# A change to a kernel

A Trainium2 kernel in raw Bass. Each change is traced through the code before it is run; then its result is given, and at the end why.

## The inputs

From the reference program:

~~~python
D_MODEL = 1024
BATCH = 1
SEQ = 2048
DEPTH = 1
DEC_BATCH = 8
DEC_SEQ = 8
PAST_LEN = 4096
PAGE_SIZE = 128
GLA_HEADS = 8
GLA_DK = 32
GLA_DV = 64
GLA_LOW_RANK = 16
GLA_GATE_NORM = 16.0
GLA_CHUNK = 64
SWA_HEADS = 8
SWA_KV_HEADS = 2
SWA_DIM = 64
WINDOW = 128
SWA_BLOCK = 128
MIX_WIDTH = GLA_HEADS * GLA_DV + SWA_HEADS * SWA_DIM
D_FF = -(-8 * D_MODEL // (3 * 256)) * 256
PLE_DIM = 256
EPS = 1e-6
IN_SPLITS = (GLA_HEADS * GLA_DK, GLA_HEADS * GLA_DK, GLA_HEADS * GLA_DV, GLA_HEADS * GLA_DV,
             GLA_LOW_RANK, SWA_HEADS * SWA_DIM, SWA_KV_HEADS * SWA_DIM, SWA_KV_HEADS * SWA_DIM)
D_IN = sum(IN_SPLITS)
kernel_name = "hymba_gla_swa_sink_alibi_decode_step"
_drawn_inputs = setup_inputs
def setup_inputs(seed: int = 0) -> dict:
    key = jax.random.key(seed)
    ks = jax.random.split(key, 24)
    f32 = jnp.float32
    def nrm(k, shape, scale):
        return jax.random.normal(k, shape, f32) * scale
    def gain(k, n):
        return 1.0 + 0.05 * jax.random.normal(k, (DEPTH, n), f32)
    w_buf = min(WINDOW, PAST_LEN)
    return {
        "x_prompt": nrm(ks[0], (BATCH, SEQ, D_MODEL), 1.0),
        "x_sample": nrm(ks[1], (DEC_BATCH, DEC_SEQ, D_MODEL), 1.0),
        "p_prompt": nrm(ks[2], (DEPTH, BATCH, SEQ, PLE_DIM), 1.0),
        "p_sample": nrm(ks[3], (DEPTH, DEC_BATCH, DEC_SEQ, PLE_DIM), 1.0),
        "state_gla": nrm(ks[4], (DEPTH, DEC_BATCH, GLA_HEADS, GLA_DK, GLA_DV), 0.5),
        "cache_swa_k": nrm(ks[5], (DEPTH, DEC_BATCH, w_buf, SWA_KV_HEADS, SWA_DIM), 1.0),
        "cache_swa_v": nrm(ks[6], (DEPTH, DEC_BATCH, w_buf, SWA_KV_HEADS, SWA_DIM), 1.0),
        "w_pre_mix": gain(ks[7], D_MODEL),
        "w_in": nrm(ks[8], (DEPTH, D_MODEL, D_IN), D_MODEL ** -0.5),
        "gla_gate_up": nrm(ks[9], (DEPTH, GLA_LOW_RANK, GLA_HEADS * GLA_DK), GLA_LOW_RANK ** -0.5),
        "gla_gate_b": nrm(ks[10], (DEPTH, GLA_HEADS * GLA_DK), 0.1),
        "gla_norm_w": gain(ks[11], GLA_DV),
        "swa_sinks": nrm(ks[12], (DEPTH, SWA_HEADS), 1.0),
        "w_out": nrm(ks[13], (DEPTH, MIX_WIDTH, D_MODEL), MIX_WIDTH ** -0.5),
        "w_post_mix": gain(ks[14], D_MODEL),
        "w_pre_ffn": gain(ks[15], D_MODEL),
        "w_gate": nrm(ks[16], (DEPTH, D_MODEL, D_FF), D_MODEL ** -0.5),
        "w_up": nrm(ks[17], (DEPTH, D_MODEL, D_FF), D_MODEL ** -0.5),
        "w_down": nrm(ks[18], (DEPTH, D_FF, D_MODEL), D_FF ** -0.5),
        "w_post_ffn": gain(ks[19], D_MODEL),
        "w_ple_gate": nrm(ks[20], (DEPTH, D_MODEL, D_MODEL), D_MODEL ** -0.5),
        "w_ple_proj": nrm(ks[21], (DEPTH, PLE_DIM, D_MODEL), PLE_DIM ** -0.5),
    }
def setup_inputs(seed=0):
    import zlib
    import numpy as np
    out = dict(_drawn_inputs(seed))
    spreads = {}
    factors = {'swa_sinks': 2.744}
    for name, (base, spread) in spreads.items():
        noise = np.random.default_rng([zlib.crc32(name.encode()), seed]).standard_normal(out[name].shape)
        drawn = base * np.exp(spread * noise) if base else spread * noise
        out[name] = __import__('jax').numpy.asarray(drawn.astype(out[name].dtype))
    for name, factor in factors.items():
        out[name] = (out[name] * factor).astype(out[name].dtype)
    return out
~~~

## The kernel

This version passes the check below. Parts that the changes do not touch are left out, as marked.

~~~python
from contextlib import ExitStack
import numpy as np
import concourse.bass as bass
from concourse import mybir
f32 = mybir.dt.float32
f32r = mybir.dt.float32r
u32 = mybir.dt.uint32
ACT = mybir.ActivationFunctionType
ALU = mybir.AluOpType
AX = mybir.AxisListType
P = 128
D_MODEL, SEQ, DEC_BATCH, DEC_SEQ, PLE_DIM, D_FF = 1024, 2048, 8, 8, 256, 2816
HEADS, DK, DV, LOW_RANK, KV_HEADS, SWA_DIM, WINDOW = 8, 32, 64, 16, 2, 64, 128
GATE_NORM, EPS = 16.0, 1e-6
CHUNKS = 4
LR_COLS, LR_SETS = 32, 4
PT = SEQ // CHUNKS
TILES = PT // P
NT = CHUNKS * TILES
DB = 2
NS = DEC_BATCH // DB
DT = DB * DEC_SEQ
SAMPLE = DEC_BATCH * DEC_SEQ
WIDE = PT + SAMPLE
HW = WIDE // 2
KM = D_MODEL // P
# ... lines 27 to 34 left out
ZQ, ZK, ZV, ZSQ, ZSK, ZSV, ZG, ZN = 0, 2, 4, 8, 12, 13, 14, 16
# ... lines 36 to 40 left out
def width(c):
    return WIDE if wide(c) else PT
# ... lines 43 to 45 left out
        self.kind, self.c, self.w, self.groups = kind, c, w, groups
# ... lines 47 to 73 left out
N_W = W_PLE + len(PLE_ORDER)
# ... lines 75 to 101 left out
UNITS, FIRST, BOUNDS = [], {}, {}
for _ph in PHASES:
    FIRST[_ph] = len(UNITS)
    UNITS += phase_units(*_ph)
# ... lines 106 to 114 stand in the diff
NG = G0[-1]
GROUP = {(_u.kind, _u.c, _m) + ((_u.groups[0][1][0][0] // 4,) if _u.kind == "dn" else ()): G0[_n] + _i
         for _n, _u in enumerate(UNITS) for _i, (_m, _) in enumerate(_u.groups)}
def done(n):
    return G0[n + 1]
def phase_done(kind, c):
    return G0[BOUNDS[(kind, c)][1]]
# ... lines 122 to 130 left out
for _n, _u in enumerate(UNITS):
    _b = 0
    for _i, (_m, _ks) in enumerate(_u.groups):
        _b += len(_ks)
        _at = PART0[_n] + (_b * PARTS[_n] - 1) // 8 + 1
        EVICT[_at].append((_n, _i))
    if _u.kind == "u":
        _f = _u.groups[0][0]
        _wait = 0
        if _f % 4 == 0 and _f:
            _wait = sum(1 for x in FFN if x[0] == "dn" and x[1] == _f // 4 - 1)
# ... lines 142 to 147 stand in the diff
for _n in range(NU):
    _free = [0, 1] if any(RAW[max(_n - 1, 0):_n + 5]) else [0, 1, 2]
    _s = min(_free, key=lambda s: -1 if _last[s] is None else _last[s])
    SLOT.append(_s)
    BEFORE.append(_last[_s])
    _last[_s] = _n
RAW_IN = [sum(1 for _m in range(_n + 1) if RAW[_m] and SLOT[_m] == SLOT[_n]) for _n in range(NU)]
STORES = RAW_IN
CACHED_IN = [sum(1 for _m in range(_n + 1) if not RAW[_m] and SLOT[_m] == SLOT[_n]) for _n in range(NU)]
FIRST_USE = {}
for _n, _u in enumerate(UNITS):
    FIRST_USE.setdefault(_u.w, _n)
LOADS = [[] for _ in range(NU)]
for _n in range(2, NU):
# ... lines 162 to 166 left out
    else:
        _at = max(_n - 3, 0 if BEFORE[_n] is None else BEFORE[_n] + 1)
        if SLOT[_n] == 2:
            _at = max(_at, max(m for m in range(_n) if RAW[m]))
        assert _at <= _n - 1
    LOADS[max(_at, 0)].append(_n)
NORMS = ["X0", "X1", "X2", "M0", "F0", "P0", "M1", "X3", "F1", "P1", "M2", "F2", "P2", "M3", "F3", "P3"]
# ... lines 174 to 179 stand in the diff
    p = part_of(kind, c, i)
    assert p <= NPART
    BESIDE[p].append(step)
def norm_steps(kind, c, name, sq, mean, nm, per=2, sp=None):
# ... lines 184 to 191 stand in the diff
        if sp is True:
            beside(kind, c, nm + i // per, "sp", name, ks)
# ... lines 194 to 196 left out
    norm_steps(kind, c, name, None, 11, 14, sp=True)
# ... lines 198 to 200 left out
def tile_steps(kind, c, first, stride, tiles, gap=14):
    last = 0
    for i, t in enumerate(tiles):
        n = 16 if t < NT else 10
        off = gap * min(i, TILES) + 8 * max(0, i - TILES)
        for s in range(n):
            last = first + int((off + s) * stride)
            beside(kind, c, last, "tile", t, s)
    return last
def chunk_tiles(c):
# ... lines 211 to 217 stand in the diff
def gate_steps(kind, c, first, of):
    for s in range(9):
# ... lines 220 to 298 left out
        self.sem, self.a, self.b = sem, a, b
# ... lines 300 to 303 left out
def build(nc, A, O):
    ctx = ExitStack()
    with ctx:
        def sb(name, shape, dt=f32):
            return ctx.enter_context(nc.sbuf_tensor(name, shape, dt))
        def sem(name):
            return ctx.enter_context(nc.semaphore(name))
        wh = [sb(f"wh{s}", [P, KM * P], f32r) for s in range(2)]
        wl = [sb(f"wl{s}", [P, KM * P], f32r) for s in range(2)]
# ... lines 313 to 320 stand in the diff
        lev_mask = sb("lev_mask", [P, LEVELS, P // 2], u32)
        keep = sb("keep", [P, WIDE])
        dist = sb("dist", [P, 2, 2, P])
        bias_dec = sb("bias_dec", [P, P + DT])
        sinks = sb("sinks", [P, HEADS])
# ... lines 326 to 332 stand in the diff
        Sd = sb("Sd", [P, DB, 2, 4 * DV])
# ... lines 334 to 351 left out
        def put(region, offset, name, shape, dt=f32, over=0):
            n = int(np.prod(shape[1:])) * 4
            assert offset + n <= SZ[region] + over, (name, offset + n, SZ[region])
            return nc.alloc_sbuf_tensor_at(name, shape, dt, offset=start[region] + offset)
# ... lines 356 to 409 left out
        scd = put("R", sc_at, "scd", [P, P + DT])
        ptd = put("R", sc_at + 1024, "ptd", [P, 2 * P])
        ktok2 = put("R", sc_at + 4096, "ktok2", [P, DB, 2 * P])
        assert r.used <= 2 * w_
        h = Scratch()
        HP = [PT, SAMPLE]
# ... lines 416 to 423 stand in the diff
        ogd = [nc.dram_tensor(f"ogd{c}", [P, 4, width(c)], f32).ap() for c in range(CHUNKS)]
        whd = nc.dram_tensor("whd", [N_W, P, KM * P], f32).ap()
        wld = nc.dram_tensor("wld", [N_W, P, KM * P], f32).ap()
        hd = [nc.dram_tensor(f"hd{c}", [P, KM, width(c)], f32).ap() for c in range(CHUNKS)]
# ... lines 428 to 431 left out
        def banks(b, c, part=slice(0, P)):
            return ps[part, b:b + 2, 0:HW] if wide(c) else ps[part, b, :]
        def halves(c):
            return [(i, slice(i * HW, i * HW + HW)) for i in range(2)] if wide(c) else [(0, slice(0, PT))]
# ... lines 436 to 479 left out
        def key_bank(hf, g):
            return ps[:, g, :] if hf else ps[:, 4 + 2 * g, :]
        def update_at(t, b, q):
            n = 2 * DV * b + DV * q
            return ps[:, 2 if t < NT else 6, n:n + DV]
        def lane(ap, n):
            return ap.rearrange("p (n a) -> p n a", a=1)
        first_in, consts_in, consts_set = sem("first_in"), sem("consts_in"), sem("consts_set")
# ... lines 488 to 494 stand in the diff
        x_in = [sem(f"x_in{k}") for k in range(KM)]
# ... lines 496 to 498 left out
        g_out = [sem(f"g_out{q}") for q in range(2)]
# ... lines 500 to 505 stand in the diff
        a_sig, a_gh, v_gl = sem("a_sig"), sem("a_gh"), sem("v_gl")
# ... lines 507 to 509 left out
        h_sq, h_tanh, h_mean, h_guess, h_gg, h_newt, h_o = (sem("h_sq"), sem("h_tanh"), sem("h_mean"), sem("h_guess"),
# ... lines 511 to 548 left out
        def sq_at(name, k):
            return NORMS.index(name) * KM + k + 1
        def ss_at(name, k):
            return NORMS.index(name) * (KM - 1) + k
# ... lines 553 to 573 left out
        H_O = {c: 4 * (max(i for i, x in enumerate(H_ORD) if x[0] == c) + 1) for c in range(CHUNKS)}
        SPLIT_FREE = {"X0": 0, "X1": 0, "O0": phase_done("z", 1), "X2": phase_done("z", 0), "F0": phase_done("out", 0),
                      "O1": GROUP[("u", 0, KF - 1)] + 1, "P0": phase_done("z", 2), "X3": phase_done("ple", 0),
                      "F1": phase_done("out", 1), "O2": GROUP[("u", 1, KF - 1)] + 1, "P1": phase_done("z", 3),
# ... lines 578 to 584 stand in the diff
                 (pair_mask[:], A["pair_mask"]),
                 (lev_mask[:, :, :], A["lev_mask"]), (keep[:], A["keep"]),
# ... lines 587 to 590 left out
        def _(sp):
            def load_weights(n):
                s, before = SLOT[n], BEFORE[n]
                if RAW[n]:
# ... lines 595 to 600 left out
                    sp.dma_start(w_raw[s][:], A["w"][UNITS[n].w, :, :]).then_inc(w_in[s], 16)
                    return
                if before is not None:
                    sp.wait_ge(gd, done(before))
                    if RAW[before]:
                        sp.wait_ge(w_out[s], 32 * STORES[before])
                if s == 2:
                    split = [m for m in range(n) if RAW[m]][-1]
# ... lines 609 to 616 stand in the diff
                sp.dma_start(whd[UNITS[n].w, :, :], wh[s][:].bitcast(f32)).then_inc(w_out[s], 16)
                sp.wait_ge(w_lod, RAW_NO[n] + 1)
                sp.dma_start(wld[UNITS[n].w, :, :], wl[s][:].bitcast(f32)).then_inc(w_out[s], 16)
# ... lines 620 to 676 left out
            def evict(n, i):
                u = UNITS[n]
                m, g = u.groups[i][0], G0[n] + i
                if u.kind == "z":
                    src = zst[m % 4]
                    sp.wait_ge(*evicted(g))
                    if m >= ZG:
                        sp.dma_start(ogd[u.c][:, m - ZG, :], src[:, 0:width(u.c)]).then_inc(z_out[m % 4], 16)
                        return
                    sp.dma_start(zd[:, m, u.c * PT:(u.c + 1) * PT], src[:, 0:PT]).then_inc(z_out[m % 4], 16)
                    if wide(u.c):
                        sp.dma_start(zds[:, m, :], src[:, PT:WIDE]).then_inc(z_out[m % 4], 16)
# ... lines 689 to 726 left out
            def step(what, *a):
# ... lines 728 to 745 left out
                elif what == "gate" and a[1] in (6, 8):
# ... lines 747 to 749 left out
                    sp.dma_start(zd[:, ZG + q, c * PT:(c + 1) * PT], ga[q][:, 0:PT]).then_inc(g_out[q], 16)
                    if wide(c):
                        sp.dma_start(zds[:, ZG + q, :], ga[q][:, PT:WIDE]).then_inc(g_out[q], 16)
                elif what == "nm" and a[0][0] == "M":
                    name, ks = a
                    c = int(name[1])
                    for k in ks:
                        sp.wait_ge(v_res, add_at(name, k))
                        sp.dma_start(hd[c][:, k, :], mixO[:, k, 0:width(c)]).then_inc(h_out[k], 16)
# ... lines 759 to 799 left out
        def _(gp):
# ... lines 801 to 887 left out
            gp.wait_ge(consts_set, N_SET)
# ... lines 889 to 894 left out
        def _(act):
# ... lines 896 to 902 left out
            def split(n):
# ... lines 904 to 909 left out
                A_(wh[s][:], w_raw[s][:], ACT.Copy).then_inc(w_hi, 1)
            def evict(n, i):
# ... lines 912 to 916 left out
                if u.kind == "z":
# ... lines 918 to 920 left out
                    A_(flat(zst[m % 4][:, 0:width(c)], c), acc(g, c), ACT.Copy, scale=scale).then_inc(ev[g % 2], 1)
                elif u.kind == "out":
                    A_(flat(mixO[:, m, 0:width(c)], c), acc(g, c), ACT.Copy).then_inc(ev[g % 2], 1)
                elif u.kind == "g":
# ... lines 925 to 927 left out
                    A_(flat(ta[:, 0:width(c)], c), acc(g, c), ACT.Tanh, scale=0.5).then_inc(a_sig, 1)
                elif u.kind == "dn":
                    if (16 * KM * c if not wide(c) else 0) > 0:
                        act.wait_ge(y_out, 16 * KM * c if not wide(c) else 0)
                    A_(flat(mF(c, m), c), acc(g, c), ACT.Copy).then_inc(ev[g % 2], 1)
                elif u.kind == "proj":
# ... lines 934 to 938 left out
                    A_(flat(dst, c), acc(g, c), ACT.Copy).then_inc(ev[g % 2], 1)
                elif u.kind == "ple":
# ... lines 941 to 943 left out
                    A_(flat(ta[:, 0:width(c)], c), acc(g, c), ACT.Tanh, scale=0.5).then_inc(ev[g % 2], 1)
            def m_block(u):
                return u.groups[0][1][0][0] // 4
            def late(c, f):
# ... lines 948 to 957 left out
                A_(dst[:, f % 4, :], tb[:, 0:width(c)], ACT.Copy, scale=0.5).then_inc(a_gh, 1)
# ... lines 959 to 968 left out
            def squares(name, ks):
                i = NORMS.index(name)
                n = width(int(name[1]))
                for k in ks:
# ... lines 973 to 975 left out
                            act.wait_ge(v_newt, 3 * i)
# ... lines 977 to 982 stand in the diff
                table(LOGS)
                act.wait_ge(t_mean, i + 1)
                A_(flat(ssq[:, 0:n], c), banks(0, c), ACT.Ln, bias=cols[:, C_EPS:C_EPS + 1]).then_inc(a_guess, 1)
                act.wait_ge(a_guess, 2 * i + 1)
                wait_applied(name)
                A_(rs[:, 0:n], ssq[:, 0:n], ACT.Exp, scale=-0.5).then_inc(a_guess, 1)
# ... lines 989 to 992 left out
            def large(name, ks):
                kind, c = name[0], int(name[1])
                hi = split_at(name)[0]
                for k in ks:
                    if kind in "XF":
                        act.wait_ge(v_nm, NORMS.index(name) * KM + k + 1)
# ... lines 999 to 1028 left out
            def head(c, part, s):
# ... lines 1030 to 1032 left out
                if s == 1:
# ... lines 1034 to 1037 left out
                        act.wait_ge(a_o.sem, a_o.at(t, 1))
                        act.wait_ge(v_put.sem, v_put.at(t, 2 * (L if t < NT else LD)))
# ... lines 1040 to 1051 stand in the diff
                        act.wait_ge(h_mean, 2 * i + jj + 1)
                        A_(hu[part][:, js, :], head_mean(part, jj), ACT.Ln, bias=cols[:, C_EPS:C_EPS + 1]
                           ).then_inc(h_guess, 1)
                    for jj in range(2):
                        js = slice(2 * jj, 2 * jj + 2)
                        act.wait_ge(h_guess, 4 * i + jj + 1)
                        A_(hrs[part][:, js, :], hu[part][:, js, :], ACT.Exp, scale=-0.5).then_inc(h_guess, 1)
# ... lines 1059 to 1077 left out
            def diagonal(t):
# ... lines 1079 to 1082 left out
                A_(dsb[0:w, :], ps[0:w, 3, P:P + HEADS], ACT.Copy).then_inc(a_sv.sem, 1)
                if t_pv.at(t, 0) > 0:
                    act.wait_ge(t_pv.sem, t_pv.at(t, 0))
                A_((vsp[t % 2] if t < NT else vdn)[0:w, :], ps[0:w, 3, 0:P], ACT.Copy).then_inc(a_sv.sem, 1)
            def values(t):
                w = tw(t)
                act.wait_ge(t_vt.sem, t_vt.at(t, 1))
                if t_o.at(t, 0) > 0:
                    act.wait_ge(t_o.sem, t_o.at(t, 0))
                A_(vtok[0:w, :], ps[0:w, 2, :], ACT.Copy).then_inc(a_vt.sem, 1)
            def by_token(t):
                w = tw(t)
                act.wait_ge(t_kt.sem, t_kt.at(t, 1))
                if t < NT:
                    A_(ktok[:], ps[:, 3, 0:2 * P], ACT.Copy).then_inc(a_kt.sem, 1)
                else:
                    A_(ktok2[0:w, :, :].rearrange("p b n -> p (b n)"), ps[0:w, 6, :], ACT.Copy).then_inc(a_kt.sem, 1)
# ... lines 1100 to 1115 left out
            def by_key(t, hf):
                act.wait_ge(t_pt.sem, t_pt.at(t, hf + 1))
                for g in range(2):
                    A_(pt[hf][:, g, :], key_bank(hf, g), ACT.Copy).then_inc(a_pt.sem, 1)
# ... lines 1120 to 1124 left out
            def out_window(t):
                act.wait_ge(t_pv.sem, t_pv.at(t, 1))
                for b, r_ in spans(t):
                    n = 4 * (r_.stop - r_.start)
                    o = tokens(t).start
                    A_(mixO[:, 4:8, o + r_.start:o + r_.stop],
                       ps[:, 2, n * b:n * b + n].rearrange("p (m i) -> p m i", m=4), ACT.Copy).then_inc(a_pv.sem, 1)
# ... lines 1132 to 1160 left out
            def sample_tile(t, s):
                j = t - NT
                if s == 0:
# ... lines 1164 to 1166 left out
                    A_(sqd[:, :].rearrange("p (b m i) -> p m b i", b=DB, m=4),
                       zs(t, ZSQ, ZSQ + 4).rearrange("p m (b i) -> p m b i", b=DB), ACT.Copy).then_inc(a_q.sem, 1)
# ... lines 1169 to 1184 left out
                elif s == 5:
                    by_token(t)
                    act.wait_ge(v_den.sem, v_den.at(t, 2))
                    A_(scd[:], scd[:], ACT.Copy, scale=st_dec[:, 7:8]).then_inc(a_norm.sem, 1)
                elif s == 7:
                    act.wait_ge(t_pt.sem, t_pt.at(t, 1))
                    A_(ptd[:, 0:P], ps[:, 4, 0:P], ACT.Copy).then_inc(a_pt.sem, 1)
                    A_(ptd[0:DT, P:2 * P], ps[0:DT, 4, P:2 * P], ACT.Copy).then_inc(a_pt.sem, 1)
                elif s == 9:
                    out_gla(t)
                    out_window(t)
# ... lines 1196 to 1201 stand in the diff
                    large(*a)
                elif what == "gate":
                    gate(*a)
                elif what == "head":
                    head(*a)
                elif what == "tile":
                    (prompt_tile if a[0] < NT else sample_tile)(*a)
                elif what == "psplit":
# ... lines 1210 to 1213 left out
                    A_(dst, src, ACT.Copy).then_inc(p_hi, 1)
            table(LOGS)
            act.wait_ge(first_in, 16 * len(first_loads))
            act.wait_ge(consts_set, N_SET)
# ... lines 1218 to 1233 left out
        def _(dve):
# ... lines 1235 to 1271 left out
            def late(c, f):
                w = width(c)
                dve.wait_ge(a_gh, c * KF + f + 1)
                hi, lo = (gh3, gl3) if wide(c) else (gh, gl)
                V.scalar_tensor_tensor(lo[:, f % 4, :], tb[:, 0:w], 0.5, hi[:, f % 4, :].bitcast(f32), ALU.mult,
                                       ALU.subtract).then_inc(v_gl, 1)
            def add_squares(name, ks):
                n = width(int(name[1]))
                for k in ks:
                    if k == 0:
                        continue
                    dve.wait_ge(a_sq, sq_at(name, k))
# ... lines 1284 to 1289 stand in the diff
                u = ssq[:, 0:n]
                dve.wait_ge(a_guess, 2 * i + 2)
# ... lines 1292 to 1297 left out
            def apply(name, ks):
# ... lines 1299 to 1308 left out
                if kind in "MP":
                    for k in ks:
                        src = norm_src(name, k)
                        dve.wait_ge(r_in[k], 16 * (ADDS.index(name) + 1))
                        dve.wait_ge(v_nm, i * KM + k + 1)
                        V.tensor_tensor(src, src, residual(name, k), ALU.add).then_inc(v_res, 1)
            def small(name, ks):
                kind, c = name[0], int(name[1])
                hi, lo = split_at(name)
                for k in ks:
# ... lines 1319 to 1322 left out
                    V.tensor_tensor(lo[:, k, :], src, hi[:, k, :].bitcast(f32), ALU.subtract).then_inc(a_lo, 1)
            def gate(c, s):
                n = width(c)
                def pre(q):
                    dve.wait_ge(t_gate, 2 * c + q + 1)
# ... lines 1328 to 1333 stand in the diff
                                    ).then_inc(v_ga, 1)
# ... lines 1335 to 1337 left out
                def sums(q):
                    dve.wait_ge(a_ga, 4 * c + 2 * q + 2)
                    V.scalar_tensor_tensor(gb[q][:, 0:n], ga[q][:, 0:n], 0.0, gb[q][:, 0:n], ALU.min, ALU.subtract
# ... lines 1341 to 1351 left out
            def head(c, part, s):
                i = H_ORD.index((c, part))
                mix = mixO[:, :, PT:WIDE] if part else mixO[:, :, 0:PT]
# ... lines 1355 to 1380 stand in the diff
            def masked_queries(t):
# ... lines 1382 to 1427 left out
            def maxima(t):
# ... lines 1429 to 1437 left out
                V.tensor_tensor(st[:, 4, :], sinks[:], st[:, 2, :], ALU.subtract).then_inc(v_max.sem, 1)
# ... lines 1439 to 1490 left out
            def sample_tile(t, s):
# ... lines 1492 to 1496 left out
                elif s == 2:
# ... lines 1498 to 1502 left out
                    V.tensor_tensor(scd[:], ps[:, 4, 0:P + DT], bias_dec[:], ALU.add).then_inc(v_sc.sem, 1)
# ... lines 1504 to 1509 left out
                    V.tensor_tensor(st_dec[:, 2:3], sink_dec[:], st_dec[:, 5:6], ALU.subtract).then_inc(v_max.sem, 1)
# ... lines 1511 to 1518 left out
                    update(t)
# ... lines 1520 to 1525 stand in the diff
                    apply(*a)
                elif what == "sp":
                    small(*a)
                elif what == "gate":
                    gate(*a)
                elif what == "head":
# ... lines 1532 to 1534 left out
                elif what == "psplit":
                    c, = a
                    dve.wait_ge(p_hi, c + 1)
                    if wide(c):
                        src, hi, lo = p_raw3[:, :, :], ph3[:, :, :], pl3[:, :, :]
                    else:
                        src, hi, lo = p_raw[:, :, :], ph[:, :, :], pl[:, :, :]
                    V.tensor_tensor(lo, src, hi.bitcast(f32), ALU.subtract).then_inc(p_lo, 1)
            for b in zeroed:
                V.memset(b[(slice(None),) * len(b.shape)], 0.0).then_inc(consts_set, 1)
            dve.wait_ge(first_in, 16 * len(first_loads))
# ... lines 1546 to 1551 stand in the diff
            split(1)
            newton("X0")
            for k in range(KM + 1):
                if k < KM:
                    apply("X0", [k])
                if k:
                    small("X0", [k - 1])
# ... lines 1559 to 1569 left out
        def _(pe):
            MM, TR = nc.tensor.matmul, nc.tensor.transpose
# ... lines 1572 to 1589 left out
            def by_part(n, part, first):
                u, g = UNITS[n], G0[n]
                ks = u.groups[0][1]
                todo = [(x, k, blk) for x in range(3) for k, blk in ks]
                if part == 0 and g >= 2:
                    pe.wait_ge(*evicted(g - 2))
                for y in range(24 * part // PARTS[n], 24 * (part + 1) // PARTS[n]):
# ... lines 1597 to 1602 stand in the diff
                        pe.wait_ge(a_lo, split_val(operand_name(u), k))
                    mm = products(n, g, k, blk, (x,), y == 0, y == 23)
                    if y == 23:
                        mm.then_inc(gd, 1)
            def pair(n, part):
                if part == 0:
                    for m in (n, n + 1):
# ... lines 1610 to 1616 stand in the diff
                for b in range(8 * part // total, 8 * (part + 1) // total):
                    k, blk = UNITS[n].groups[0][1][b]
                    pe.wait_ge(a_lo, split_val(operand_name(UNITS[n]), k))
# ... lines 1620 to 1623 left out
            def dense(n, part):
                u = UNITS[n]
                first = n in FIRST.values() or (u.kind == "ple" and UNITS[n - 1].kind == "proj")
                lo_, hi_ = 8 * part // PARTS[n], 8 * (part + 1) // PARTS[n]
                xh, xl = operand(u)
                if n in PAIRED or n - 1 in PAIRED:
                    pair(n if n in PAIRED else n - 1, part if n in PAIRED else PARTS[n - 1] + part)
# ... lines 1631 to 1637 stand in the diff
                        pe.wait_ge(w_lod, RAW_NO[n] + 1)
                if n in BY_PART:
                    by_part(n, part, first)
                    return
                for b in range(lo_, hi_):
# ... lines 1643 to 1656 left out
                    for x, (ww, xx) in enumerate(((wh, xh), (wh, xl), (wl, xh))):
                        for hh, r_ in halves(u.c):
                            out = ps[:, 4 + 2 * (g % 2) + hh, 0:HW] if wide(u.c) else ps[:, 5 + 2 * (g % 2), :]
                            last = MM(out, ww[SLOT[n]][:, w_], xx[:, kk, r_], start=(j == 0 and x == 0),
                                      stop=(j == len(ks) - 1 and x == 2))
                    if j == len(ks) - 1:
# ... lines 1663 to 1671 stand in the diff
                    hi, lo = split_at(f"X{c}")
                    b = 2 if wide(c) else 4
# ... lines 1674 to 1676 left out
                    for hh, r_ in halves(c):
                        for n in range(KM // LR_SETS):
                            for x, part in enumerate((hi, lo)):
                                for j in range(LR_SETS):
                                    k = n * LR_SETS + j
                                    last = MM(ps[LR_COLS * j:LR_COLS * (j + 1), b + hh, 0:r_.stop - r_.start],
                                              w_lr[:, k, :], part[:, k, r_].bitcast(f32), start=(n == 0 and x == 0),
                                              stop=(n == KM // LR_SETS - 1 and x == 1))
                    last.then_inc(t_lr, 1)
                if s in (2, 4):
# ... lines 1687 to 1691 left out
                    for hh, r_ in halves(c):
                        last = MM(ps[:, b + hh, 0:r_.stop - r_.start], gate_up[:, q * P:(q + 1) * P],
                                  ta[:, r_], start=True, stop=True)
                    last.then_inc(t_gate, 1)
# ... lines 1696 to 1712 stand in the diff
                i, w = level_index(t, l), tw(t)
# ... lines 1714 to 1722 left out
                for q in range(2):
                    for r_ in range(2):
                        last = MM(level_bank(r_, l, w)[:, q * 2 * rt:(q + 1) * 2 * rt].rearrange("p (h i) -> p h i", h=2),
                                  kd[i % 4][rows(r_), q, 0:w], qd[i % 4][rows(r_), q, :, 0:rt], start=True, stop=True)
                last.then_inc(t_lev.sem, 1)
            def prompt_scores(t, rnd):
# ... lines 1729 to 1741 left out
                for m in (2 * rnd, 2 * rnd + 1):
                    for g in range(2):
                        last = MM(score_bank(m, g), zt[t % 2][rows(g), ZSQ + m, :], kw[t % 2][rows(g), :, :],
                                  start=True, stop=True)
                last.then_inc(t_sc.sem, 1)
            def first_groups(t):
                return (phase_done("z", 3) - 1, phase_done("z", 3) - 2) if t // TILES == 2 else ()
            def diagonal(t):
# ... lines 1750 to 1754 left out
                for q in range(2):
                    last = MM(ps[0:w, 3, P:P + HEADS].rearrange("p (r q h) -> p q r h", r=2, q=2)[:, q, :, :],
                              qk[:, q, 0:w], head_mask[:].rearrange("p (r h) -> p r h", r=2), start=True, stop=True)
                last.then_inc(t_sv.sem, 1)
            def values(t):
                w = tw(t)
                if a_pv.at(t, 0) > 0:
                    pe.wait_ge(a_pv.sem, a_pv.at(t, 0))
                for j in range(4):
                    last = TR(ps[0:w, 2, j * P:(j + 1) * P], zs(t, ZV + j, ZV + j + 1)[:, 0, :], ident[:])
                last.then_inc(t_vt.sem, 1)
            def by_token(t):
# ... lines 1767 to 1772 left out
                for b, _ in spans(t):
                    for q in range(2):
                        last = TR(ps[0:w, 3 if t < NT else 6, (2 * b + q) * P:(2 * b + q + 1) * P],
                                  ke[:, q, :] if t < NT else ke2[:, b, q, :], ident[:])
                last.then_inc(t_kt.sem, 1)
            def update(t):
# ... lines 1779 to 1783 left out
                for b, _ in spans(t):
                    for q in range(2):
                        for hh in range(4):
                            at, k_ = q * P + DK * hh, 4 * q + hh
                            lhs = ktok[:, at:at + DK] if t < NT else ktok2[0:w, b, at:at + DK]
                            last = MM(update_at(t, b, q)[DK * hh:DK * hh + DK, :], lhs,
                                      vtok[0:w, k_ * DV:(k_ + 1) * DV], start=True, stop=True)
                    last.then_inc(t_u.sem, 1)
            def by_key(t, hf):
                if hf == 0:
                    pe.wait_ge(a_norm.sem, a_norm.at(t, HEADS))
                for g in range(2):
                    for m in range(4):
                        last = TR(key_bank(hf, g)[:, m * P:(m + 1) * P], sc[:, hf, m, g, :], ident[:])
                last.then_inc(t_pt.sem, 1)
            def out_gla(t):
# ... lines 1800 to 1816 left out
                for j in range(4):
                    out = ps[:, 0, j * w:(j + 1) * w]
                    for hh in range(2):
                        hd_ = 2 * j + hh
                        last = MM(out[DV * hh:DV * hh + DV, :], vtok[0:w, hd_ * DV:(hd_ + 1) * DV],
                                  A_t[0:w, head_at(j, hh), 0:w], start=False,
                                  stop=(j == 3))
                last.then_inc(t_o.sem, 1)
            def out_window(t):
# ... lines 1826 to 1828 left out
                for hf in range(2):
                    for g in range(2):
                        last = MM(ps[rows(g), 2, :], v_[hf][:, rows(g)], pt[hf][:, g, :], start=(hf == 0),
                                  stop=(hf == 1))
                last.then_inc(t_pv.sem, 1)
# ... lines 1834 to 1858 left out
            def sample_tile(t, s):
                if s == 1:
# ... lines 1861 to 1863 left out
                    for b in range(DB):
                        for g in range(2):
                            i = 32 * (2 * b + g)
                            last = MM(ps[i:i + 32, 4, 0:P + DT], sqd[:, 32 * b:32 * b + 32], kdec[:, b, g, :],
# ... lines 1868 to 1880 left out
                elif s == 8:
                    out_gla(t)
                    pe.wait_ge(a_pt.sem, a_pt.at(t, 2))
                    for b in range(DB):
                        out = ps[:, 2, 32 * b:32 * b + 32]
                        for g in range(2):
                            i = 32 * (2 * b + g)
                            MM(out[rows(g), :], vdec[:, b, rows(g)], ptd[:, i:i + 32], start=True, stop=False)
                            last = MM(out[rows(g), :], vdn[0:DT, rows(g)], ptd[0:DT, P + i:P + i + 32], start=False,
# ... lines 1890 to 1909 left out
    part = np.arange(P)
# ... lines 1911 to 2036 left out
~~~

## The check

Each version is built for the chip and then run in the instruction-level simulator with its race detector on. The run must end, and the outputs must be finite and agree with the reference within bounds. A version can fail by a data race, a semaphore race, a deadlock, NaN or inf, wrong values, a read of memory that it has not written, or a refusal by the build. The simulator fills memory that was never written with NaN and refuses most reads of bytes that still belong to an earlier tile.

## Change 1, to the kernel above

~~~diff
--- before.py
+++ after.py
@@ -106,9 +106,6 @@
     BOUNDS[_ph] = (FIRST[_ph], len(UNITS))
 NU = len(UNITS)
 PAIRED = [FIRST[("z", 0)], FIRST[("ple", 3)] + 2]
-BY_PART = {_n for _n in range(NU) if len(UNITS[_n].groups) == 1
-           and (any(BOUNDS[_ph][0] <= _n < BOUNDS[_ph][1] for _ph in (("z", 0), ("z", 1))) or _n in FIRST.values())
-           and _n not in PAIRED and _n - 1 not in PAIRED}
 G0 = [0]
 for _u in UNITS:
     G0.append(G0[-1] + len(_u.groups))
@@ -142,6 +139,11 @@
         LATE[PART0[_n + 1 + _wait]].append((_u.c, _f))
 RAW = [any(FIRST[ph] <= _n < BOUNDS[ph][1] for ph in (("z", 0), ("out", 0), ("ffn", 0), ("ple", 0)))
        for _n in range(NU)]
+def _u_kind(n):
+    return UNITS[n].kind, UNITS[n].c
+BY_PART = {_n for _n in range(NU) if len(UNITS[_n].groups) == 1
+           and (RAW[_n] or _u_kind(_n) in (("z", 1), ("z", 2)) or _n in FIRST.values())
+           and _n not in PAIRED and _n - 1 not in PAIRED}
 RAW_NO = [sum(RAW[:_n]) for _n in range(NU)]
 SLOT, BEFORE, COUNT = [], [], []
 _last = {0: None, 1: None, 2: None}
@@ -174,6 +176,7 @@
 SPLITS = ["X0", "X1", "O0", "X2", "F0", "O1", "P0", "X3", "F1", "O2", "P1", "F2", "O3", "P2", "F3", "P3"]
 IN_D = {"X0", "X2", "P0", "X3", "P1", "P2"}
 READER = {"X": "z", "O": "out", "F": "g", "P": "ple"}
+TWO_PASS = [n for n in NORMS if n not in ("X0", "P3")]
 ADDS = ["M0", "P0", "M1", "P1", "M2", "P2", "M3", "P3"]
 BESIDE = [[] for _ in range(NPART + 1)]
 def beside(kind, c, i, *step):
@@ -184,8 +187,8 @@
     if sq is not None:
         for i in range(2):
             beside(kind, c, sq + i, "sq", name, list(range(4 * i, 4 * i + 4)))
-    for i, s in enumerate(("mean", "ln", "newt")):
-        beside(kind, c, mean + i, s, name)
+    for i, s in enumerate(("halve", "mean", "ln", "newt") if name in TWO_PASS else ("mean", "ln", "newt")):
+        beside(kind, c, mean + i - (name in TWO_PASS and mean > 0), s, name)
     for i in range(0, KM, per):
         ks = list(range(i, i + per))
         beside(kind, c, nm + i // per, "nm", name, ks)
@@ -211,7 +214,7 @@
     return list(range(c * TILES, c * TILES + TILES)) + (list(range(NT, NT + NS)) if wide(c) else [])
 def head_steps(kind, c, first, of):
     for part in range(2 if wide(of) else 1):
-        for s in range(9):
+        for s in range(10):
             beside(kind, c, first, "head", of, part, s)
             first += 1
     return first
@@ -313,8 +316,11 @@
         w_lr = sb("w_lr", [P, KM, LR_COLS])
         gate_up = sb("gate_up", [P, 2 * P])
         cols = sb("cols", [P, N_COLS])
+        mean_at = -(-nc.sbuf_base // 32) * 32
         mean_w = sb("mean_w", [P, P])
         head_w = sb("head_w", [P, P])
+        mean_r, head_r = [nc.alloc_sbuf_tensor_at(f"mean_r{s}", [P, P], f32r, offset=mean_at + s * P * 4)
+                          for s in range(2)]
         ident = sb("ident", [P, P])
         head_mask = sb("head_mask", [P, 4])
         pair_mask = sb("pair_mask", [P, 2])
@@ -326,7 +332,9 @@
         sink_dec = sb("sink_dec", [P, 1])
         ta = sb("ta", [P, WIDE])
         tb = sb("tb", [P, WIDE])
+        sq_at = -(-nc.sbuf_base // 32) * 32
         sq = [sb(f"sq{s}", [P, WIDE]) for s in range(2)]
+        sp_ = [nc.alloc_sbuf_tensor_at(f"ssq_part{s}", [P, WIDE], f32r, offset=sq_at + s * WIDE * 4) for s in range(2)]
         ssq = sb("ssq", [P, WIDE])
         rs = sb("rs", [P, WIDE])
         S = sb("S", [P, 2, 4 * DV])
@@ -416,8 +424,12 @@
         og = [h(f"og{i}", [P, 4, n]) for i, n in enumerate(HP)]
         tj = [h(f"tj{i}", [P, 4, n]) for i, n in enumerate(HP)]
         hsq = [h(f"hsq{i}", [P, 4, n]) for i, n in enumerate(HP)]
+        hrs_at = h.used
         hrs = [h(f"hrs{i}", [P, 4, n]) for i, n in enumerate(HP)]
+        hu_at = h.used
         hu = [h(f"hu{i}", [P, 4, n]) for i, n in enumerate(HP)]
+        h_parts = [[put("R", o + 4 * 4 * PT * i, f"h_part{x}{i}", [P, 4, n], f32r) for i, n in enumerate(HP)]
+                   for x, o in enumerate((hrs_at, hu_at))]
         ps = ctx.enter_context(nc.psum_tensor("ps", [P, 8, 512], f32))
         zd = nc.dram_tensor("zd", [P, ZN, SEQ], f32).ap()
         zds = nc.dram_tensor("zds", [P, ZN, SAMPLE], f32).ap()
@@ -488,7 +500,8 @@
         w_in = [sem(f"w_in{s}") for s in range(2)]
         w_hi, w_lod = sem("w_hi"), sem("w_lod")
         w_out = [sem(f"w_out{s}") for s in range(2)]
-        w_parts = [sem(f"w_parts{s}") for s in range(3)]
+        w_large = [sem(f"w_large{s}") for s in range(3)]
+        w_small = [sem(f"w_small{s}") for s in range(3)]
         gd = sem("group_done")
         ev = [sem(f"evicted{s}") for s in range(2)]
         x_first = [sem(f"x_first{k}") for k in range(KM)]
@@ -500,6 +513,7 @@
         zt_in = [sem(f"zt_in{s}") for s in range(2)]
         og_in, p_in, y_out = sem("og_in"), sem("p_in"), sem("y_out")
         kd_in, sv_in, s_out, last_out = sem("kd_in"), sem("sv_in"), sem("s_out"), sem("last_out")
+        a_sh, v_sl, h_hi, h_lo = sem("a_sh"), sem("v_sl"), sem("h_hi"), sem("h_lo")
         a_sq, v_ss, t_mean, a_guess, v_newt = sem("a_sq"), sem("v_ss"), sem("t_mean"), sem("a_guess"), sem("v_newt")
         v_nm, v_res, a_hi, a_lo = sem("v_nm"), sem("v_res"), sem("a_hi"), sem("a_lo")
         p_hi, p_lo = sem("p_hi"), sem("p_lo")
@@ -578,7 +592,7 @@
                       "F2": phase_done("out", 2), "O3": GROUP[("u", 2, KF - 1)] + 1, "P2": phase_done("ple", 1),
                       "F3": phase_done("out", 3), "P3": GROUP[("u", 3, KF - 1)] + 1}
         zeroed = [S, Sd, Sc, kdec, vsp[0], vsp[1], ke2]
-        N_SET = len(zeroed) + 2
+        N_SET = len(zeroed) + 3
         first_loads = [(cols[:], A["cols"]), (mean_w[:], A["mean_w"]), (w_lr[:, :, :].rearrange("p k r -> p (k r)"), A["w_lr"]),
                        (gate_up[:], A["gate_up"])]
         loads = [(head_w[:], A["head_w"]), (ident[:], A["ident"]), (head_mask[:], A["head_mask"]),
@@ -609,8 +623,8 @@
                     sp.wait_ge(w_lod, RAW_NO[split] + 1)
                 first = FIRST_USE[UNITS[n].w]
                 sp.wait_ge(w_out[SLOT[first]], 32 * STORES[first])
-                sp.dma_start(wh[s][:].bitcast(f32), whd[UNITS[n].w, :, :]).then_inc(w_parts[s], 16)
-                sp.dma_start(wl[s][:].bitcast(f32), wld[UNITS[n].w, :, :]).then_inc(w_parts[s], 16)
+                sp.dma_start(wh[s][:].bitcast(f32), whd[UNITS[n].w, :, :]).then_inc(w_large[s], 16)
+                sp.dma_start(wl[s][:].bitcast(f32), wld[UNITS[n].w, :, :]).then_inc(w_small[s], 16)
             def store_weights(n):
                 s = SLOT[n]
                 sp.wait_ge(w_hi, RAW_NO[n] + 1)
@@ -977,6 +991,10 @@
                     if k >= 3:
                         act.wait_ge(v_ss, ss_at(name, k - 2))
                     A_((sq[k % 2] if k else ssq)[:, 0:n], norm_src(name, k), ACT.Square).then_inc(a_sq, 1)
+            def halve(name):
+                n = width(int(name[1]))
+                act.wait_ge(v_ss, ss_at(name, KM - 1))
+                A_(sp_[0][:, 0:n], ssq[:, 0:n], ACT.Copy).then_inc(a_sh, 1)
             def root(name):
                 i, c = NORMS.index(name), int(name[1])
                 n = width(c)
@@ -1040,12 +1058,16 @@
                     for jj in range(2):
                         js = slice(2 * jj, 2 * jj + 2)
                         A_(hsq[part][:, js, :], mix[:, js, :], ACT.Square).then_inc(h_sq, 1)
+                    for jj in range(2):
+                        js = slice(2 * jj, 2 * jj + 2)
+                        act.wait_ge(h_sq, 2 * i + jj + 1)
+                        A_(h_parts[0][part][:, js, :], hsq[part][:, js, :], ACT.Copy).then_inc(h_hi, 1)
                     table(TANHS)
                     act.wait_ge(og_in, 16 * (i + 1))
                     for jj in range(2):
                         js = slice(2 * jj, 2 * jj + 2)
                         A_(tj[part][:, js, :], og[part][:, js, :], ACT.Tanh, scale=0.5).then_inc(h_tanh, 1)
-                if s == 3:
+                if s == 4:
                     table(LOGS)
                     for jj in range(2):
                         js = slice(2 * jj, 2 * jj + 2)
@@ -1196,6 +1218,8 @@
             def step(what, *a):
                 if what == "sq":
                     squares(*a)
+                elif what == "halve":
+                    halve(*a)
                 elif what == "ln":
                     root(*a)
                 elif what == "sp":
@@ -1284,6 +1308,11 @@
                     if k >= 2:
                         dve.wait_ge(v_ss, ss_at(name, k - 1))
                     V.tensor_tensor(ssq[:, 0:n], ssq[:, 0:n], sq[k % 2][:, 0:n], ALU.add).then_inc(v_ss, 1)
+            def halve(name):
+                n = width(int(name[1]))
+                dve.wait_ge(a_sh, TWO_PASS.index(name) + 1)
+                V.tensor_tensor(sp_[1][:, 0:n], ssq[:, 0:n], sp_[0][:, 0:n].bitcast(f32), ALU.subtract
+                                ).then_inc(v_sl, 1)
             def newton(name):
                 i, c = NORMS.index(name), int(name[1])
                 n = width(c)
@@ -1328,6 +1357,7 @@
                     b = 2 if wide(c) else 6 - 2 * q
                     if c == 0 and q == 0:
                         dve.wait_ge(consts_in, 16 * len(loads))
+                        V.tensor_copy(head_r[:], head_w[:]).then_inc(consts_set, 1)
                     if c:
                         dve.wait_ge(g_out[q], G_VAL[c - 1])
                     V.tensor_scalar(flat(ga[q][:, 0:n], c), banks(b, c), cols[:, C_GB + q:C_GB + q + 1], None, ALU.add
@@ -1355,26 +1385,31 @@
                 t_, r_, u_, o_ = tj[part], hrs[part], hu[part], og[part]
                 for jj in range(2):
                     js = slice(2 * jj, 2 * jj + 2)
-                    if s == 2:
+                    if s == 1:
+                        dve.wait_ge(h_hi, 2 * i + jj + 1)
+                        V.tensor_tensor(h_parts[1][part][:, js, :], hsq[part][:, js, :],
+                                        h_parts[0][part][:, js, :].bitcast(f32), ALU.subtract
+                                        ).then_inc(h_lo, 1)
+                    elif s == 2:
                         dve.wait_ge(h_tanh, 2 * i + jj + 1)
                         V.scalar_tensor_tensor(t_[:, js, :], t_[:, js, :], 1.0, o_[:, js, :], ALU.add, ALU.mult
                                                ).then_inc(h_gg, 1)
-                    elif s == 4:
+                    elif s == 5:
                         dve.wait_ge(h_guess, 4 * i + 2 + jj + 1)
                         V.tensor_tensor(u_[:, js, :], r_[:, js, :], r_[:, js, :], ALU.mult).then_inc(h_newt, 1)
-                    elif s == 5:
+                    elif s == 6:
                         dve.wait_ge(h_newt, 6 * i + jj + 1)
                         V.scalar_tensor_tensor(u_[:, js, :], head_mean(part, jj), cols[:, C_EPS:C_EPS + 1], u_[:, js, :],
                                                ALU.add, ALU.mult).then_inc(h_newt, 1)
-                    elif s == 6:
+                    elif s == 7:
                         dve.wait_ge(h_newt, 6 * i + 2 + jj + 1)
                         V.scalar_tensor_tensor(r_[:, js, :], u_[:, js, :], -3.0, r_[:, js, :], ALU.add, ALU.mult
                                                ).then_inc(h_newt, 1)
-                    elif s == 7:
+                    elif s == 8:
                         dve.wait_ge(h_newt, 6 * i + 4 + jj + 1)
                         dve.wait_ge(h_gg, 2 * i + jj + 1)
                         V.tensor_tensor(r_[:, js, :], r_[:, js, :], t_[:, js, :], ALU.mult).then_inc(h_o, 1)
-                    elif s == 8:
+                    elif s == 9:
                         dve.wait_ge(h_o, 4 * i + jj + 1)
                         V.scalar_tensor_tensor(mix[:, js, :], mix[:, js, :], cols[:, C_HN:C_HN + 1], r_[:, js, :],
                                                ALU.mult, ALU.mult).then_inc(h_o, 1)
@@ -1520,6 +1555,8 @@
             def step(what, *a):
                 if what == "sq":
                     add_squares(*a)
+                elif what == "halve":
+                    halve(*a)
                 elif what == "newt":
                     newton(*a)
                 elif what == "nm":
@@ -1546,6 +1583,7 @@
             V.tensor_scalar(cols[:, 0:4 * KM], cols[:, 0:4 * KM], -0.5, None, ALU.mult).then_inc(consts_set, 1)
             V.tensor_scalar(cols[:, C_HN:C_HN + 1], cols[:, C_HN:C_HN + 1], -0.25, None, ALU.mult
                             ).then_inc(consts_set, 1)
+            V.tensor_copy(mean_r[:], mean_w[:]).then_inc(consts_set, 1)
             dve.wait_ge(consts_set, N_SET)
             add_squares("X0", range(KM))
             split(0)
@@ -1597,6 +1635,8 @@
                     x, k, blk = todo[y]
                     if y == 16 and RAW[n]:
                         pe.wait_ge(w_lod, RAW_NO[n] + 1)
+                    elif y == 16:
+                        pe.wait_ge(w_small[SLOT[n]], 16 * CACHED_IN[n])
                     if first and x == 0:
                         pe.wait_ge(a_hi, split_val(operand_name(u), k))
                     elif first and x == 1:
@@ -1610,7 +1650,8 @@
                         if RAW[m]:
                             pe.wait_ge(w_lod, RAW_NO[m] + 1)
                         else:
-                            pe.wait_ge(w_parts[SLOT[m]], 32 * CACHED_IN[m])
+                            pe.wait_ge(w_large[SLOT[m]], 16 * CACHED_IN[m])
+                            pe.wait_ge(w_small[SLOT[m]], 16 * CACHED_IN[m])
                         if G0[m] >= 2:
                             pe.wait_ge(*evicted(G0[m] - 2))
                 total = PARTS[n] + PARTS[n + 1]
@@ -1631,7 +1672,9 @@
                     return
                 if part == 0:
                     if not RAW[n]:
-                        pe.wait_ge(w_parts[SLOT[n]], 32 * CACHED_IN[n])
+                        pe.wait_ge(w_large[SLOT[n]], 16 * CACHED_IN[n])
+                        if n not in BY_PART:
+                            pe.wait_ge(w_small[SLOT[n]], 16 * CACHED_IN[n])
                     elif n in BY_PART:
                         pe.wait_ge(w_hi, RAW_NO[n] + 1)
                     else:
@@ -1663,9 +1706,17 @@
                         last.then_inc(gd, 1)
             def mean(name):
                 c = int(name[1])
-                pe.wait_ge(v_ss, ss_at(name, KM - 1))
-                for hh, r_ in halves(c):
-                    last = MM(ps[:, hh, 0:r_.stop - r_.start], mean_w[:], ssq[:, r_], start=True, stop=True)
+                if name in TWO_PASS:
+                    pe.wait_ge(v_sl, TWO_PASS.index(name) + 1)
+                    for hh, r_ in halves(c):
+                        for x in range(2):
+                            last = MM(ps[:, hh, 0:r_.stop - r_.start], mean_r[:], sp_[x][:, r_],
+                                      start=(x == 0), stop=(x == 1))
+                else:
+                    pe.wait_ge(v_ss, ss_at(name, KM - 1))
+                    for hh, r_ in halves(c):
+                        last = MM(ps[:, hh, 0:r_.stop - r_.start], mean_r[:].bitcast(f32), ssq[:, r_], start=True,
+                                  stop=True)
                 last.then_inc(t_mean, 1)
             def gate(c, s):
                 if s == 0:
@@ -1696,17 +1747,21 @@
             def head(c, part, s):
                 if s != 2:
                     return
+                hi, lo = h_parts[0][part], h_parts[1][part]
                 i = H_ORD.index((c, part))
                 n = HP[part]
                 t = chunk_tiles(c)[-1]
                 for j in range(4):
-                    pe.wait_ge(h_sq, 2 * i + j // 2 + 1)
+                    if i == 0 and j == 0:
+                        pe.wait_ge(consts_set, N_SET + 1)
+                    pe.wait_ge(h_lo, 2 * i + j // 2 + 1)
                     if part == 0 and j == 0:
                         pe.wait_ge(a_pv.sem, a_pv.at(t, 1 if t < NT else DB))
                     if part == 1 and j == 0:
                         pe.wait_ge(h_newt, 6 * (i - 1) + 4)
                     out = ps[:, j, :] if part == 0 else ps[:, j // 2, (j % 2) * SAMPLE:(j % 2 + 1) * SAMPLE]
-                    last = MM(out, head_w[:], hsq[part][:, j, :], start=True, stop=True)
+                    MM(out, head_r[:], hi[:, j, :], start=True, stop=False)
+                    last = MM(out, head_r[:], lo[:, j, :], start=False, stop=True)
                     if j % 2:
                         last.then_inc(h_mean, 1)
             def level(t, l):
~~~

### Trace

1. Hunks in diff order.
 - `BY_PART` moves below `RAW`; it gains the `RAW` phases out 0, ffn 0, ple 0 and z 2.
 - `TWO_PASS`: 14 of the 16 `NORMS`, without X0 and P3.
 - `norm_steps`: a "halve" step at `mean - 1`, or all shifted when `mean` is 0. `head_steps`: 10 steps.
 - f32r aliases: `mean_r`/`head_r` over `mean_w`/`head_w`; `sp_` over `sq`; `h_parts` over `hrs` and `hu`.
 - `w_parts` becomes `w_large` and `w_small`; new `a_sh, v_sl, h_hi, h_lo`; `N_SET` +1.
 - ACT and DVE `halve`; ACT and DVE head splits; `head_r` and `mean_r` copies.
 - PE: `by_part` waits `w_small` at y 16; `pair` and `dense` wait both; `mean` and `head` use two f32r passes.

2. BY_PART. Is any single-group unit without 24 products admitted? `todo` holds 3 times the k list, and the loop runs to 24 with `y == 23` closing the group. A z, out, g, u or ple group contracts KM = 8 blocks, which gives 24. Down units contract blocks of at most four and projection units two k (PLE_DIM 256), so `b in range(8*part...)` fills them with several groups; `len(groups) == 1` keeps them out. The body of `products` is left out, but `by_part` already served units in `FIRST.values()`. A single group still completes in the last part, so `EVICT` is unaffected.

3. Weight semaphores. Load n issues wh with `w_large` +16, then wl with `w_small` +16. For the first cached unit of a slot the waits are 16 and 16; for the third, 48 and 48. Could a later load's engine completions fill an earlier count? The next load on the slot waits `gd, done(before)`. Unit `before` reached its last product only after waiting the full large count and, at y 16, the full small count; units outside BY_PART wait both at part 0, and `pair` waits both. At most one load per semaphore is in flight, which meets the Trainium skill's DMA page rule of one semaphore per in-flight slot. Products at y 0 to 15 are x = 0 and 1, both from `wh`; y 16 begins `wl`. y = 16 is met exactly once, since the part ranges tile 0..24.

4. RAW units now in BY_PART. Part 0 waits `w_hi, RAW_NO[n] + 1`, y 16 waits `w_lod, RAW_NO[n] + 1`. `wl` is read only from y 16. DVE's split of `wl` may run while PE reads `wh`, which is disjoint. For a first unit, x = 0 waits `a_hi` and x = 1 `a_lo`; x = 2 rereads `xh`, already waited. Part 0 waits `evicted(g - 2)`, so the bank is free of its last reader. Lines 1643-1656, the dense path's other waits, are left out; nothing printed names a wait they would need.

5. `mean_r` occupies the 512 bytes of `mean_w`, `head_r` the next 512, given 32-byte alignment. The copy runs in place with exact overlap, so each element is read at its own position. DVE has waited `first_in`, so `mean_w` is there. `consts_set` reaches 7 zeroings + 2 scalings + 1 copy = 10 = `N_SET`. The eleventh increment, for `head_r`, follows DVE's own `wait_ge(consts_set, N_SET)`; it cannot stand in for one of the ten in the ACT or Pool waits. `head_w` is ready: the copy follows `consts_in` for all `loads`. PE's first head waits `N_SET + 1`. X0's mean reads `mean_r` through `v_ss`, whose adds follow DVE's `N_SET` wait.

6. Names. `sq_at` is an integer, later redefined by `def sq_at(name, k)`. Does `sp_` receive the function? The list is built at once, before the def, so it uses the integer. The step is closed by the eager comprehension.

7. Halving data, for X1 (TWO_PASS index 0). ACT waits `v_ss, ss_at("X1", 7)`, seven adds past X0's, so every read of `sq[0]`, `sq[1]` is over; it writes `sp_[0]`, `a_sh` = 1. DVE waits 1, reads `ssq` (its own last add completed, since ACT waited for it), writes `sp_[1]`, `v_sl` = 1. PE waits 1 and reads both; `t_mean` rises to 2. ACT `root` overwrites `ssq` only after `t_mean`. The last, F3, is index 13 and waits 14.
 Next norm: could a square land in `sq[1]` while PE still reads `sp_[1]`? `squares` has `act.wait_ge(v_newt, 3 * i)`; Newton follows `a_guess`, which follows `t_mean`. The condition on that wait is left out, but `ssq` reuse at k = 0 needs it, and k = 1 and 2 follow on ACT.

8. Halving order. Does ACT's halve come before the squares it waits for? With `sq` given, squares stand at sq and sq+1, appended before halve; halve at mean-1 is safe when mean is at least sq+2. With `None, 11, 14` the halve is at 10, Newton still at 13, before 14. With mean 0, halve, mean, ln, Newton take 0..3, and a nm at 3 is appended after Newton. The calls with other numbers and the squares of the `None` norms are left out, so a deadlock there cannot be shown or excluded.

9. Mean operands. Both sides f32r, [128,128] against 512 columns, or 288 per half when wide; output within one bank. x = 0 starts and x = 1 accumulates before another start in that bank. Hi plus lo keeps precision; mean weights are constants rounded by the copy. If, as their role suggests, they are 1/1024 and 1/64, rounding loses nothing; the host arrays are left out.

10. Head memory. `hrs0` is 4·512·4 = 8192 bytes, so part 1 sits at `4*4*PT` = 8192 past it; `h_parts` agree with packed `hrs` and `hu`. ACT at s 1 waits `h_sq` 2i+jj+1, writes hi into `hrs`; DVE at s 1 waits `h_hi`, writes lo into `hu`, increments `h_lo`; PE at s 2 waits `h_lo` 2i+j//2+1. ACT's Ln into `hu` at s 4 waits `h_mean`, which follows PE's reads of that pair; Exp into `hrs` follows Ln. DVE's s 5 to 9 are the old 4 to 8, each still behind its semaphore.

11. Earlier writes in region R: `hrs` and `hu` are now filled at s 1, not at s 3. Could tile scratch there be live? ACT s 1 waits `a_o.at(t, 1)` and all `v_put` of the chunk's last tile, the same gate that already protects `hsq` in this region. ACT's own `out_window`, which waits `t_pv`, comes before when the tile is complete. The layout of the tile scratch is left out, so this closes only as far as those waits reach. The previous head's DVE reads of `r_` precede later `v_put` increments if DVE makes them.

12. Head PSUM. For part 1, columns (j%2)·64 of bank j//2: j = 1's start clears bits of the bank, but j = 0's hi and lo are both issued already, so nothing is lost. Head reading by DVE at s 6 precedes part 1's `h_newt, 6*(i-1)+4` wait, and s 6 stands before part 1's s 2. The one longer step shifts later parts; `assert p <= NPART` would catch only a step placed past the last part of the whole program, and the margin is not visible.

13. Weighing. No certain fault found. Riskiest access: `sp_[1]` over `sq[1]`, closed by `act.wait_ge(v_ss, ss_at(name, KM - 1))` before and the `v_newt` wait after. Residual risks: halve placement (deadlock), early use of R (race). The version is expected to pass.

Verdict before the run: it passes the check (chance of passing: 75 in 100).

### Result

The version passed the check.

## Why change 1 passed

A near version read memory that it had not written, or went out of bounds:

~~~text
RuntimeError: Attempt to read data for sbuf tensor mean_w (id: 13) accessed memory that's potentially conflicting with
  - mean_r0_49 (line 322, 
~~~

From that version to this one:

~~~diff
--- before.py
+++ after.py
@@ -1716,5 +1716,6 @@
                     pe.wait_ge(v_ss, ss_at(name, KM - 1))
                     for hh, r_ in halves(c):
-                        last = MM(ps[:, hh, 0:r_.stop - r_.start], mean_w[:], ssq[:, r_], start=True, stop=True)
+                        last = MM(ps[:, hh, 0:r_.stop - r_.start], mean_r[:].bitcast(f32), ssq[:, r_], start=True,
+                                  stop=True)
                 last.then_inc(t_mean, 1)
             def gate(c, s):
~~~

The easiest break is the one-pass mean of X0 and P3, the two norms that `TWO_PASS` leaves out. `mean_at` places `mean_r0` on the bytes of `mean_w`, and `V.tensor_copy(mean_r[:], mean_w[:])` then rewrites those bytes in place under the new name. From then on a read under `mean_w` asks for bytes last written by another tensor. The near version made that read in `mean`'s else branch, `mean_w[:]`. Its message names both tensors: a read of `mean_w` "potentially conflicting with" `mean_r0_49`.

The only differing lines put `mean_r[:].bitcast(f32)` there, which keeps the f32 matmul and reads through the name that was written. The message cuts off before naming the instruction; X0's mean matmul is likely, being the first user of that branch.

The deciding rule, that in the simulator most reads, this matmul's among them, must go through the tensor that last wrote the bytes, comes from the check's text and this message.

Order also holds. The copy is the tenth `consts_set` increment (`N_SET` = 7 + 3), DVE waits for it before `add_squares("X0", ...)`, and PE waits on the resulting `v_ss`. Before the change `mean_w` had no alias to conflict with. In the near version the name differs but the address does not, so the fault is likely confined to the checker; a chip was not run.

The trace in hindsight. The forecast was right. Step 5 decided it: it noted the exact overlap, counted 10 for `N_SET`, and found that "X0's mean reads `mean_r` through `v_ss`". It did not say why the name matters: after the copy, `mean_w` can no longer be read. Step 13 named a different riskiest access.



Step 2 inferred the group sizes. Step 7 used a wait whose condition is left out. Step 8's remaining call numbers, step 9's constants and step 11's layout were also unseen. The pass settles, for the simulator only, the doubts about halve placement and early use of region R; that `assert p <= NPART` holds was settled when the version was built. Step 13 claimed no certain fault.

To carry over. When a tensor is rounded in place through an overlapping alias of another dtype, follow every later reader, including branches that keep the old precision, and check that it uses the alias that last wrote the bytes, with a bitcast if needed.
